# A change to a kernel

A Trainium2 kernel in Tile for eight cores. Each change is traced through the code before it is run; then its result is given, and at the end why.

## The inputs

From the reference program:

~~~python
D_MODEL = 2048
BATCH = 1
SEQ = 512
DEPTH = 1
D_MIX = D_MODEL
D_FOURIER = D_MIX // 2
N_FOURIER_GROUPS = 4
FOURIER_GROUP = D_FOURIER // N_FOURIER_GROUPS
D_MLSTM = D_MIX - D_FOURIER
N_MLSTM_HEADS = 4
HEAD_V = D_MLSTM // N_MLSTM_HEADS
HEAD_QK = HEAD_V // 2
D_QK = N_MLSTM_HEADS * HEAD_QK
N_GATES = 4 * N_MLSTM_HEADS
D_IN = D_FOURIER + 2 * D_QK + 2 * D_MLSTM + N_GATES
CHUNK = 64
D_FF = 5632
CONV_W = 3
N_MOD = 6
EPS = 1e-6
M_INIT = -1e30
kernel_name = "hybrid_fnet_mlstm_convffn_adaln_block"
_drawn_inputs = setup_float32
def setup_float32(seed: int = 0) -> dict:
    key = jax.random.key(0)
    ks = jax.random.split(key, 20)
    f32 = jnp.float32
    H = N_MLSTM_HEADS
    x = jax.random.normal(ks[0], (BATCH, SEQ, D_MODEL), f32)
    c = jax.random.normal(ks[1], (BATCH, D_MODEL), f32)
    w_ada = jax.random.normal(ks[2], (D_MODEL, N_MOD * D_MODEL), f32) * (0.5 * D_MODEL ** -0.5)
    b_ada = 0.02 * jax.random.normal(ks[3], (N_MOD * D_MODEL,), f32)
    norm1_w = 1.0 + 0.02 * jax.random.normal(ks[4], (D_MODEL,), f32)
    w_in = jax.random.normal(ks[5], (D_MODEL, D_IN), f32) * (D_MODEL ** -0.5)
    bi_f = -1.0 + 0.1 * jax.random.normal(ks[6], (H,), f32)
    bf_f = jnp.linspace(3.0, 6.0, H, dtype=f32) + 0.1 * jax.random.normal(ks[7], (H,), f32)
    bi_b = -1.0 + 0.1 * jax.random.normal(ks[8], (H,), f32)
    bf_b = jnp.linspace(3.0, 6.0, H, dtype=f32) + 0.1 * jax.random.normal(ks[9], (H,), f32)
    b_gates = jnp.concatenate([bi_f, bf_f, bi_b, bf_b])
    mlstm_norm_w = 1.0 + 0.02 * jax.random.normal(ks[10], (D_MLSTM,), f32)
    w_out = jax.random.normal(ks[11], (D_MIX, D_MODEL), f32) * (D_MIX ** -0.5)
    norm2_w = 1.0 + 0.02 * jax.random.normal(ks[12], (D_MODEL,), f32)
    w_up = jax.random.normal(ks[13], (D_MODEL, 2 * D_FF), f32) * (D_MODEL ** -0.5)
    w_conv = jax.random.normal(ks[14], (CONV_W, 2 * D_FF), f32) * (CONV_W ** -0.5)
    b_conv = 0.02 * jax.random.normal(ks[15], (2 * D_FF,), f32)
    w_down = jax.random.normal(ks[16], (D_FF, D_MODEL), f32) * (D_FF ** -0.5)
    norm_f_w = 1.0 + 0.02 * jax.random.normal(ks[17], (D_MODEL,), f32)
    return {"x": x, "c": c, "w_ada": w_ada, "b_ada": b_ada, "norm1_w": norm1_w,
            "w_in": w_in, "b_gates": b_gates, "mlstm_norm_w": mlstm_norm_w, "w_out": w_out,
            "norm2_w": norm2_w, "w_up": w_up, "w_conv": w_conv, "b_conv": b_conv,
            "w_down": w_down, "norm_f_w": norm_f_w}
def setup_float32(seed=0):
    import zlib
    import numpy as np
    out = dict(_drawn_inputs(seed))
    spreads = {}
    factors = {'norm1_w': 8.0, 'mlstm_norm_w': 27.951, 'norm2_w': 8.0, 'b_conv': 8.0, 'norm_f_w': 8.182}
    for name, (base, spread) in spreads.items():
        noise = np.random.default_rng([zlib.crc32(name.encode()), seed]).standard_normal(out[name].shape)
        drawn = base * np.exp(spread * noise) if base else spread * noise
        out[name] = __import__('jax').numpy.asarray(drawn.astype(out[name].dtype))
    for name, factor in factors.items():
        out[name] = (out[name] * factor).astype(out[name].dtype)
    return out
def setup_inputs():
    return {k: jnp.asarray(v).astype(jnp.bfloat16) for k, v in setup_float32(0).items()}
~~~

## The kernel

This version passes the check below. Parts that the changes do not touch are left out, as marked.

~~~python
import ml_dtypes
import numpy as np
import concourse.bass as bass
from concourse import mybir
BF = mybir.dt.bfloat16
F32 = mybir.dt.float32
ALU = mybir.AluOpType
ACT = mybir.ActivationFunctionType
GROUPS = [list(range(8))]
AXES = ("core_a", "core_b", "hbm")
EPS = 1e-6
P = 128
SEQ = 512
FF = 704
NCH = 11
def input_shard_spec():
    return {"w_out": (None, AXES), "w_down": (AXES, None)}
def _tables():
    t = np.arange(512)[:, None].astype(np.float64)
    s = np.arange(512)[None, :].astype(np.float64)
    ang = 2 * np.pi * ((t * s) % 512) / 512
    cs = np.concatenate([np.cos(ang)[:, 0:257], np.sin(ang)[:, 1:256]], axis=1)
# ... lines 23 to 38 left out
def kernel(tc, ins, outs):
# ... lines 40 to 43 left out
    d_f = nc.inline_tensor(f32t, "ktab_f")
    def allgather(dst, src, pat):
        with tc.collective(replica_groups=GROUPS, shared_outs=[dst], sems=1) as cc:
            (recv,) = cc.sems
            inc = cc.remote_dma_broadcast_einops(dst, src, remote_sem=recv, repeat=pat)
            cc.wait_inc(recv, inc, acquire=[dst])
    history = []
    small = []
    def load(out_, in_, depth=3, after=None):
        i = nc.sync.dma_start(out=out_, in_=in_)
        if after is not None:
            tc.add_manual_dep(
                getattr(i, "ins", i),
                after.name,
                mybir.DependencyInfo(mybir.DependencyClass.Sync, mybir.DependencyReason.DATA),
                reason="keeps the queues free for the exchange",
            )
        if len(history) >= depth:
            tc.add_manual_dep(
                getattr(i, "ins", i),
                history[-depth].name,
                mybir.DependencyInfo(mybir.DependencyClass.Sync, mybir.DependencyReason.DATA),
                reason="bounded load queue",
            )
        history.append(getattr(i, "ins", i))
        if small:
            o, s_ = small.pop(0)
            nc.sync.dma_start(out=o, in_=s_)
    def alltoall(dst, src, pat="R P S F -> S P R F"):
        with tc.collective(replica_groups=GROUPS, shared_outs=[dst], sems=1) as cc:
            (recv,) = cc.sems
            inc = cc.remote_dma_broadcast_einops(dst, src, remote_sem=recv, rearrange=pat)
            cc.wait_inc(recv, inc, acquire=[dst])
    ET = mybir.EngineType
# ... lines 78 to 83 left out
    ):
# ... lines 85 to 88 left out
        identb = kp.tile([P, 128], BF, name="identb")
        cst = kp.tile([P, 4, 512], BF, name="cst")
        cgsg = kp.tile([P, 2, 2, 256], BF, name="cgsg")
        ftab = kp.tile([P, 5, 128], F32, name="ftab")
        identf, tri_le, tri_ge = ftab[:, 0, :], ftab[:, 1, :], ftab[:, 2, :]
        ones_f = kp.tile([P, 128], F32, name="ones_f")
        ones_b = kp.tile([P, 128], BF, name="ones_b")
        eps_t = kp.tile([P, 1], F32, name="eps_t")
# ... lines 97 to 99 left out
        rt1 = kp.tile([46, 128], BF, name="rt1")
        rt2 = kp.tile([64, 128], BF, name="rt2")
        vec1 = kp.tile([P, 46], F32, name="vec1")
        vec2 = kp.tile([P, 4, NCH], F32, name="vec2")
        bg = kp.tile([P, 16], BF, name="bg")
        nfw = kp.tile([P, 256], BF, name="nfw")
        mnw = kp.tile([P, 128], BF, name="mnw")
        modv = kp.tile([P, 12], F32, name="modv")
        sc = kp.tile([P, 16, 2], BF, name="sc")
        scf = kp.tile([P, 16], F32, name="scf")
        wout = kp.tile([P, 16, 256], BF, name="wout")
        wcs = kp.tile([P, 8, 2, 256], BF, name="wcs")
        wup = kp.tile([P, 16, 1472], BF, name="wup")
        xq = kp.tile([P, 2, 8, 260], F32, name="xq")
        xo = kp.tile([P, 4, 256], BF, name="xo")
        xoT = kp.tile([P, 2, 512], BF, name="xoT")
# ... lines 116 to 129 left out
        with (
            tc.sbuf_pool(name="wada", bufs=2) as wap,
            tc.sbuf_pool(name="ph1", bufs=1) as p1,
        ):
            ada_tiles = {}
            ada_src = ins["w_ada"].rearrange("(k p) c -> p k c", p=128)
            def load_ada(i, n=4, pool=None, after=None):
                t = (pool or wap).tile([P, 16, 256], BF, name="wada")
                s = 16 // n
                for q in range(n):
                    load(
                        t[:, s * q : s * q + s, :],
                        ada_src[:, s * q : s * q + s, bass.ds(pid * 256 + i * 2048, 256)],
                        after=after if q == 0 else None,
                    )
                ada_tiles[i] = t
            def calc_ada(i):
                t = ada_tiles[i]
                ps = psm.tile([P, 2, 2], F32, name="sm")
# ... lines 149 to 160 left out
            wg = p1.tile([P, 16, 16], BF, name="wg")
            wqk = p1.tile([P, 16, 128], BF, name="wqk")
            wuvo = p1.tile([P, 16, 384], BF, name="wuvo")
            xT = p1.tile([P, 16, 512], BF, name="xT")
            pb = p1.tile([P, 4, 384], BF, name="pb")
            px_cm = tc.sbuf_pool(name="px", bufs=1)
            px = px_cm.__enter__()
            xts = []
            for i in range(4):
                if i == 2:
                    load_ada(0)
                    load_ada(1)
                xt = px.tile([P, 2048], BF, name=f"xt{i}")
                for q in range(2):
                    load(xt[:, q * 1024 : q * 1024 + 1024], ins["x"][0, i * 128 : i * 128 + 128, q * 1024 : q * 1024 + 1024])
                xts.append(xt)
            qbase = 1024 + (pid % 2) * 512 + (pid // 2) * 128
            for q in range(2):
                load(wqk[:, 8 * q : 8 * q + 8, :], wsrc[:, 8 * q : 8 * q + 8, bass.ds(qbase, 128)])
            load(wg[:], wsrc[:, :, 4096:4112])
            for q in range(2):
# ... lines 182 to 186 left out
                if q == 0:
                    load(ftab[:], d_f[:, :].rearrange("p (a c) -> p a c", a=5))
            load(cst[:], d_bf[:, 128 : 128 + 2048].rearrange("p (a c) -> p a c", a=4))
            small.append((mnw[:], ins["mlstm_norm_w"][bass.ds(pid * 128, 128)].unsqueeze(0).to_broadcast([P, 128])))
            small.append((nfw[:], ins["norm_f_w"][bass.ds(pid * 256, 256)].unsqueeze(0).to_broadcast([P, 256])))
            for q in range(4):
                src = ins["b_conv"] if q == 0 else ins["w_conv"][q - 1]
                r0 = q * NCH
                small.append((rt2[r0 : r0 + 5, :], src[bass.ds(pid * FF, 640)].rearrange("(m p) -> m p", p=128)))
                small.append((rt2[r0 + 5 : r0 + 6, 0:64], src[bass.ds(pid * FF + 640, 64)].unsqueeze(0)))
                small.append((rt2[r0 + 5 : r0 + 6, 64:128], src[bass.ds(pid * FF + 5632 + 640, 64)].unsqueeze(0)))
                small.append(
                    (rt2[r0 + 6 : r0 + 11, :], src[bass.ds(pid * FF + 5632, 640)].rearrange("(m p) -> m p", p=128))
                )
            def load_wout():
                for q in range(4):
                    load(wout[:, 4 * q : 4 * q + 4, :], ins["w_out"].rearrange("(k p) c -> p k c", p=128)[:, 4 * q : 4 * q + 4, :])
                load(cgsg[:], d_bf[:, 2176 : 2176 + 1024].rearrange("p (a t c) -> p a t c", a=2, t=2))
            upsrc = ins["w_up"].rearrange("(k p) c -> p k c", p=128)
            def load_up(c0, c1, after=None):
                for q in range(4):
                    for v in range(2):
                        load(
                            wup[:, 4 * q : 4 * q + 4, 768 * v + c0 : 768 * v + c1],
                            upsrc[:, 4 * q : 4 * q + 4, bass.ds(pid * FF + v * 5632 + c0, c1 - c0)],
                            after=after if q == 0 and v == 0 else None,
                        )
            tps = ptp.tile([P, 64], BF, name="tp")
            nc.tensor.transpose(tps[:, 0:46], rt1[:], identb[0:46, 0:46])
            nc.vector.tensor_copy(vec1[:], tps[:, 0:46])
            nc.scalar.activation(scf[:], vec1[:, 0:16], ACT.Silu)
# ... lines 218 to 220 left out
            rx = p1.tile([P, 4], F32, name="rx")
            g1 = p1.tile([P, 16], F32, name="g1")
            shl = p1.tile([P, 16, 2], BF, name="shl")
            wgf = p1.tile([P, 16, 16], F32, name="wgf")
            wg2 = p1.tile([P, 16, 32], BF, name="wg2")
            def x_tile(i):
                xt = xts[i]
                nc.scalar.activation(junk, xt[:], ACT.Square, accum_out=rx[:, i : i + 1])
                for hf in range(2):
                    tp = ptp.tile([P, 8, 128], BF, name="tp")
                    for k in range(8):
                        kk = hf * 8 + k
                        nc.tensor.transpose(tp[:, k, :], xt[:, kk * 128 : kk * 128 + 128], identb[:])
                    nc.vector.tensor_copy(xT[:, hf * 8 : hf * 8 + 8, i * 128 : i * 128 + 128], tp[:])
            x_tile(0)
            x_tile(1)
            wrm = kp.tile([P, 1], F32, name="wrm")
            nc.scalar.activation(wrm[:], eps_t[:], ACT.Sqrt)
            calc_ada(0)
            calc_ada(1)
# ... lines 241 to 243 left out
            mg = kp.tile([P, 8, 4], F32, name="mg")
            allgather(mg[:], modv[:, 0:4], "R p f -> S p R f")
            for i in range(4):
                nc.gpsimd.tensor_copy(xo[:, i, :], xts[i][:, bass.ds(pidg * 256, 256)])
            x_tile(2)
            nc.vector.scalar_tensor_tensor(
# ... lines 250 to 252 left out
                in1=vec1[:, 28:44].rearrange("p (r h) -> p r h", h=2),
                op0=ALU.add,
                op1=ALU.mult,
            )
# ... lines 257 to 260 left out
            px_cm.__exit__(None, None, None)
            pm_cm = tc.sbuf_pool(name="pm", bufs=1, reuse_waits="tile")
            pm_ = pm_cm.__enter__()
            qkh = p1.tile([P, 16, 128], BF, name="qkh")
            qkl = p1.tile([P, 16, 128], BF, name="qkl")
            def split(k0, k1):
                for k in range(k0, k1):
                    nc.scalar.mul(qkh[:, k, :], wqk[:, k, :], g1[:, k : k + 1])
                    nc.vector.scalar_tensor_tensor(
                        out=qkl[:, k, :], in0=wqk[:, k, :], scalar=g1[:, k : k + 1], in1=qkh[:, k, :], op0=ALU.mult, op1=ALU.subtract
                    )
            nc.vector.tensor_tensor(
# ... lines 273 to 276 left out
            split(0, 4)
            nc.scalar.activation(rx[:], rx[:], ACT.Sqrt, scale=1.0 / 2048, bias=eps_t[:])
            nc.vector.reciprocal(rx[:], rx[:])
            split(4, 8)
            rxd = pm_.tile([P, 4, 128], F32, name="nmd", bufs=2)
            for i in range(4):
                nc.vector.tensor_scalar(out=rxd[:, i, :], in0=identb[:], scalar1=rx[:, i : i + 1], scalar2=None, op0=ALU.mult)
            rxb = pm_.tile([P, 512], F32, name="rxb")
            split(8, 11)
            split(11, 16)
            sw = p1.tile([P, 4], F32, name="sw")
            gsh = p1.tile([P, 16], F32, name="gsh")
            gall = p1.tile([P, 4, 16], F32, name="gall")
            hdv = pidv // 2
            gsel = pm_.tile([P, 4, 4], F32, name="gsel")
            gI = [gsel[:, :, 0], gsel[:, :, 2]]
            fg = pm_.tile([P, 2, 4], F32, name="fg")
            lf = pm_.tile([P, 2, 4], F32, name="lf")
            ea = pm_.tile([P, 2, 4], F32, name="ea")
            def gates():
                pgs = psm.tile([P, 16], F32, name="sm")
                for e in range(2):
                    for k in range(16):
                        nc.tensor.matmul(
                            pgs[:],
                            lhsT=shl[:, k, e : e + 1].to_broadcast([P, 128]),
                            rhs=wg[:, k, :],
                            start=(e == 0 and k == 0),
                            stop=(e == 1 and k == 15),
                        )
                nc.vector.tensor_tensor(out=gsh[:], in0=pgs[:], in1=bg[:], op=ALU.add)
                pg = psm.tile([P, 4, 32], F32, name="sm")
                for i in range(4):
                    for k in range(16):
                        nc.tensor.matmul(
                            pg[:, i, :], lhsT=xT[:, k, i * 128 : i * 128 + 128], rhs=wg2[:, k, :], start=(k == 0), stop=(k == 15)
                        )
                nc.vector.tensor_copy(gall[:], pg[:, :, 0:16])
                nc.vector.tensor_tensor(out=gall[:], in0=gall[:], in1=pg[:, :, 16:32], op=ALU.add)
                nc.vector.tensor_tensor(out=gall[:], in0=gall[:], in1=rx[:].unsqueeze(2).to_broadcast([P, 4, 16]), op=ALU.mult)
                nc.vector.tensor_tensor(out=gall[:], in0=gall[:], in1=gsh[:].unsqueeze(1).to_broadcast([P, 4, 16]), op=ALU.add)
                nc.vector.tensor_copy(
                    gsel[:],
                    gall[:].rearrange("p i (j h) -> p i j h", h=4)[:, :, :, bass.ds(hdv, 1)].rearrange(
                        "p i j h -> p i (j h)"
                    ),
                )
                for d in range(2):
                    nc.vector.tensor_copy(fg[:, d, :], gsel[:, :, 1 + 2 * d])
            psw = None
            def shift_half(q):
                for m in range(3):
                    for k in range(8 * q, 8 * q + 8):
                        nc.tensor.matmul(
                            psw[:, q, m, :],
                            lhsT=wuvo[:, k, m * 128 : m * 128 + 128],
                            rhs=shl[:, k, :],
                            start=(k % 8 == 0),
                            stop=(k % 8 == 7),
                        )
            brow = p1.tile([P, 384], F32, name="brow")
            Fc = pm_.tile([P, 2, 4], F32, name="Fc")
            av = pm_.tile([P, 2, 4], F32, name="av")
            mrow = [pm_.tile([1, 512], F32, name=f"mrow{d}") for d in range(2)]
            emv = pm_.tile([P, 2, 4], F32, name="emv")
            nones = pm_.tile([1, 128], F32, name="nones")
            nc.vector.memset(nones[:], -1.0)
            Dm = [pm_.tile([P, 4, 512], BF, name=f"Dm{d}") for d in range(2)]
            zer = pm_.tile([P, 4], F32, name="zer")
            nc.vector.memset(zer[:], 0.0)
            ex = pm_.tile([P, 2, 4], F32, name="ex")
            vs = pm_.tile([P, 4, 128], BF, name="vs")
            def forget_sums():
                nc.vector.scalar_tensor_tensor(
                    out=lf[:], in0=fg[:], scalar=0.0, in1=ea[:], op0=ALU.min, op1=ALU.subtract
                )
                for d in range(2):
                    rev = slice(None) if d == 0 else slice(None, None, -1)
                    nc.vector.tensor_tensor_scan(
                        out=ex[:, d, rev],
                        data0=lf[:, d, rev],
                        data1=zer[:],
                        initial=0.0,
                        op0=ALU.add,
                        op1=ALU.add,
                    )
                nc.vector.tensor_tensor(out=ex[:], in0=ex[:], in1=lf[:], op=ALU.subtract)
                pf = psm.tile([P, 2, 4], F32, name="sm")
                for d, tri in enumerate((tri_le, tri_ge)):
                    nc.tensor.matmul(pf[:, d, :], lhsT=tri, rhs=lf[:, d, :], start=True, stop=False)
                    nc.tensor.matmul(pf[:, d, :], lhsT=ones_f[:], rhs=ex[:, d, :], start=False, stop=True)
                nc.vector.tensor_copy(Fc[:], pf[:])
                for d in range(2):
                    nc.vector.tensor_tensor(out=av[:, d, :], in0=gI[d], in1=Fc[:, d, :], op=ALU.subtract)
            def scan_rows(d):
                pr = ptp.tile([1, 512], F32, name="tp")
                for i in range(4):
                    nc.tensor.transpose(pr[0:1, i * 128 : i * 128 + 128], av[:, d, i : i + 1], identf)
                arow = pm_.tile([1, 512], F32, name="arow")
                nc.scalar.copy(arow[:], pr[:])
                rev = slice(None) if d == 0 else slice(None, None, -1)
                nc.vector.tensor_tensor_scan(
                    out=mrow[d][:, rev],
                    data0=arow[:, rev],
                    data1=arow[:, rev],
                    initial=-1e30,
                    op0=ALU.max,
                    op1=ALU.max,
                )
            def row_max(d):
                nmb = ptp.tile([P, 512], F32, name="tp")
                nc.tensor.matmul(nmb[:], lhsT=nones[:], rhs=mrow[d][:], start=True, stop=True)
                nmd = pm_.tile([P, 4, 128], F32, name="nmd", bufs=2)
                nmb4 = nmb[:].rearrange("p (i c) -> p i c", i=4)
                nc.vector.tensor_tensor(
                    out=nmd[:], in0=nmb4, in1=ftab[:, 3 + d, :].unsqueeze(1).to_broadcast([P, 4, 128]), op=ALU.add
                )
                for i in range(4):
                    lo, hi = ((i + 1) * 128, 512) if d == 0 else (0, i * 128)
                    if hi > lo:
                        nc.scalar.activation(Dm[d][:, i, lo:hi], nmb[:, lo:hi], ACT.Exp, bias=av[:, d, i : i + 1])
                    nc.scalar.activation(
                        Dm[d][:, i, i * 128 : i * 128 + 128], nmd[:, i, :], ACT.Exp, bias=av[:, d, i : i + 1]
                    )
                return nmb4
            def guard(d, nmb4):
                mdg = pm_.tile([P, 4, 128], F32, name="nmd", bufs=2)
                nc.vector.tensor_tensor(out=mdg[:], in0=nmb4, in1=identf.unsqueeze(1).to_broadcast([P, 4, 128]), op=ALU.mult)
                nc.vector.reduce_sum(emv[:, d, :], mdg[:], axis=mybir.AxisListType.X)
                nc.vector.tensor_tensor(out=emv[:, d, :], in0=emv[:, d, :], in1=Fc[:, d, :], op=ALU.subtract)
                nc.scalar.activation(emv[:, d, :], emv[:, d, :], ACT.Exp)
            def scale_v(k0, k1):
                for k in range(k0, k1):
                    nc.vector.tensor_scalar(
                        out=wuvo[:, k, :], in0=wuvo[:, k, :], scalar1=g1[:, k : k + 1], scalar2=None, op0=ALU.mult
                    )
            def scale_s(k0, k1):
                for k in range(k0, k1):
                    nc.scalar.mul(wuvo[:, k, :], wuvo[:, k, :], g1[:, k : k + 1])
            pq_ = pacc.tile([P, 512], F32, name="acc")
            for k in range(16):
                nc.tensor.matmul(pq_[:], lhsT=qkh[:, k, :], rhs=xT[:, k, :], start=(k == 0), stop=False)
                nc.tensor.matmul(pq_[:], lhsT=qkl[:, k, :], rhs=xT[:, k, :], start=False, stop=(k == 15))
                if k == 3:
                    psq = psm.tile([P, 2], F32, name="sm")
                    for kk in range(16):
                        nc.tensor.matmul(psq[:], lhsT=wqk[:, kk, :], rhs=shl[:, kk, :], start=(kk == 0), stop=(kk == 15))
                    nc.vector.tensor_copy(sw[:, 0:1], psq[:, 0:1])
                    nc.vector.tensor_tensor(out=sw[:, 0:1], in0=sw[:, 0:1], in1=psq[:, 1:2], op=ALU.add)
                if k == 4:
                    gates()
                    nc.scalar.activation(ea[:], fg[:], ACT.Abs)
                    nc.scalar.activation(ea[:], ea[:], ACT.Exp, scale=-1.0)
                    nc.scalar.activation(ea[:], ea[:], ACT.Ln, bias=1.0)
                    nc.scalar.activation(wrm[:], eps_t[:], ACT.Exp)
                if k == 6:
                    prx = ptp.tile([P, 512], F32, name="tp")
                    nc.tensor.matmul(prx[:], lhsT=ones_f[:], rhs=rxd[:].rearrange("p i c -> p (i c)"), start=True, stop=True)
                    nc.scalar.copy(rxb[:], prx[:])
                if k == 7:
                    for h in range(2):
                        tp = ptp.tile([P, 512], BF, name="tp")
                        for i in range(4):
                            nc.tensor.transpose(tp[:, i * 128 : i * 128 + 128], xo[:, i, h * 128 : h * 128 + 128], identb[:])
                        nc.scalar.copy(xoT[:, h, :], tp[:])
                if k == 9:
                    psw = psm.tile([P, 2, 3, 2], F32, name="sm")
                    shift_half(0)
                if k == 11:
                    forget_sums()
                if k == 12:
                    shift_half(1)
                    sw2 = p1.tile([P, 2, 3], F32, name="sw2")
                    nc.vector.reduce_sum(sw2[:], psw[:], axis=mybir.AxisListType.X)
                    nc.vector.tensor_tensor(out=sw[:, 1:4], in0=sw2[:, 0, :], in1=sw2[:, 1, :], op=ALU.add)
                    scale_v(0, 5)
                    scale_s(5, 7)
                if k == 13:
                    scan_rows(0)
                if k == 15:
                    scan_rows(1)
            qf = p1.tile([P, 512], F32, name="qf")
            qhl = p1.tile([P, 2, 512], BF, name="qhl")
            for c0 in (0, 256):
                cs_ = slice(c0, c0 + 256)
                nc.vector.tensor_tensor(out=qf[:, cs_], in0=pq_[:, cs_], in1=rxb[:, cs_], op=ALU.mult)
                nc.scalar.activation(qhl[:, 0, cs_], qf[:, cs_], ACT.Identity, bias=sw[:, 0:1])
            for c0 in (0, 256):
                cs_ = slice(c0, c0 + 256)
                nc.vector.scalar_tensor_tensor(
                    out=qhl[:, 1, cs_], in0=qf[:, cs_], scalar=sw[:, 0:1], in1=qhl[:, 0, cs_], op0=ALU.add, op1=ALU.subtract
                )
            qks = xq[:].rearrange("p n r f -> p (n r f)")[:, 0:4096].bitcast(BF).rearrange("p (r f) -> p r f", r=8)
            allgather(qks, qhl[:].rearrange("p a t -> p (a t)"), "R p f -> S p R f")
            scale_v(7, 10)
            scale_s(10, 13)
            scale_v(13, 16)
            dgbs = []
            for m in range(3):
                dgb = p1.tile([P, 128], BF, name=f"dgb{m}")
                nc.vector.tensor_scalar(out=dgb[:], in0=identb[:], scalar1=sw[:, m + 1 : m + 2], scalar2=None, op0=ALU.mult)
                dgbs.append(dgb)
            for i in range(4):
                pa = pacc.tile([P, 384], F32, name="acc")
                for k in range(16):
# ... lines 482 to 484 left out
                    if i == 0 and k == 10:
                        n0 = row_max(0)
                    if i == 1 and k == 2:
                        n1 = row_max(1)
                if i == 0:
                    pbr = ptp.tile([P, 384], F32, name="tp")
                    for m in range(3):
                        nc.tensor.matmul(pbr[:, m * 128 : m * 128 + 128], lhsT=ones_b[:], rhs=dgbs[m][:], start=True, stop=True)
                    nc.scalar.copy(brow[:], pbr[:])
                nc.vector.scalar_tensor_tensor(
                    out=pb[:, i, :], in0=pa[:], scalar=rx[:, i : i + 1], in1=brow[:], op0=ALU.mult, op1=ALU.add
                )
                if i == 1:
# ... lines 498 to 502 left out
                if i == 2:
                    qk = pm_.tile([P, 2, 2, 512], BF, name="qk")
                    hda = pida // 2
                    nc.scalar.copy(
                        qk[:, 1].rearrange("p b t -> p (b t)"),
                        qks.rearrange("p (g a) t -> p g a t", a=2)[:, bass.ds(hda, 1), 1, :].rearrange("p g t -> p (g t)"),
# ... lines 509 to 513 left out
            sh2 = kp.tile([P, 2], BF, name="sh2")
            sh2g = kp.tile([P, 8, 2], BF, name="sh2g")
            nc.vector.tensor_copy(vs[:], pb[:, :, 128:256])
            sgo = pm_.tile([P, 4, 128], F32, name="nmd", bufs=2)
            nc.scalar.activation(sgo[:], pb[:, :, 256:384], ACT.Tanh, scale=0.5)
            folds = {}
            def fold(r, engine):
                g, hf = r // 2, r % 2
                pw = (psm if r in (2, 3) else ptp).tile([P, 2, 256], F32, name="sm" if r in (2, 3) else "tp")
# ... lines 523 to 534 left out
            def fold_out(r, engine):
                if engine == "v":
                    nc.vector.tensor_copy(wcs[:, r], folds[r][:])
                else:
                    nc.scalar.copy(wcs[:, r], folds[r][:])
            Pm = Dm
            for i in range(4):
                if i == 2:
                    pf_ = ptp.tile([P, 512], F32, name="tp")
                    for t in range(4):
                        nc.tensor.matmul(pf_[:], lhsT=pb[:, t, 0:128], rhs=cst[:, t, :], start=(t == 0), stop=(t == 3))
                    fab = kp.tile([P, 512], BF, name="fab")
                    nc.scalar.copy(fab[:], pf_[:])
                    fabs = kp.tile([P, 8, 512], BF, name="fabs")
                    allgather(fabs[:], fab[:], "R p f -> S p R f")
                st = pacc.tile([P, 512], F32, name="acc")
# ... lines 551 to 570 left out
            def pv_lists(j):
                return ((0, list(range(0, j + 1))), (1, list(range(j, 4))))
            pden = psm.tile([P, 2, 4], F32, name="sm")
# ... lines 574 to 584 left out
            for j in range(4):
                pv = pacc.tile([P, 2, 128], F32, name="acc")
# ... lines 587 to 597 left out
            dn = pm_.tile([P, 2, 4], F32, name="dn")
# ... lines 599 to 601 left out
            hss = kp.tile([P, 4], F32, name="hss")
            hjk = pm_.tile([P, 128], BF, name="hjk")
            hfa = pm_.tile([P, 4, 128], F32, name="nmd", bufs=2)
# ... lines 605 to 617 left out
            hsg = kp.tile([P, 8, 4], F32, name="hsg")
# ... lines 619 to 621 left out
            hr = kp.tile([P, 4], F32, name="hr")
# ... lines 623 to 631 left out
            tph = psm.tile([P, 512], BF, name="sm")
            hsb = kp.tile([P, 512], BF, name="hsb")
            hgs = kp.tile([P, 8, 512], BF, name="hgs")
            for j in range(4):
                hg = pm_.tile([P, 128], BF, name="hg", bufs=2)
# ... lines 637 to 647 left out
            g2 = kp.tile([P, 2], F32, name="g2")
            gg = kp.tile([P, 2], F32, name="gg")
# ... lines 650 to 654 left out
        with tc.sbuf_pool(name="ph2", bufs=1, reuse_waits="tile") as p2:
            wdn = p2.tile([P, 6, 2048], BF, name="wdn")
            x1T = p2.tile([P, 2, 512], BF, name="x1T")
# ... lines 658 to 661 left out
            for n in range(2):
                ns = slice(n * 128, n * 128 + 128)
                pE = pacc.tile([P, 512], F32, name="acc")
                pO = pacc.tile([P, 512], F32, name="acc")
# ... lines 666 to 669 left out
                ev = pw.tile([P, 257], F32, name=f"ev{n}")
                nc.scalar.copy(ev[:], pE[:, 0:257])
                y = pw.tile([P, 512], F32, name=f"y{n}")
# ... lines 673 to 678 left out
                z_ = pw.tile([P, 512], F32, name=f"yg{n}")
# ... lines 680 to 682 left out
            tps = ptp.tile([P, 64], BF, name="tp")
# ... lines 684 to 686 left out
            ssq = p2.tile([P, 4], F32, name="ssq")
            ssg = p2.tile([P, 8, 4], F32, name="ssg")
# ... lines 689 to 694 left out
            with tc.collective(replica_groups=GROUPS, shared_outs=[xgs[0], xgs[1], ssg[:]], sems=3) as cc:
                incs = []
                for n in range(2):
                    ns = slice(n * 128, n * 128 + 128)
                    pm1 = pacc.tile([P, 512], F32, name="acc")
                    for r in range(8):
                        nc.tensor.matmul(pm1[:], lhsT=wout[:, 8 + r, ns], rhs=hgs[:, r, :], start=(r == 0), stop=(r == 7))
                    pay = pw.tile([P, 512], BF, name=f"pay{n}")
# ... lines 703 to 711 left out
                    sq = pw.tile([P, 512], BF, name=f"sq{n}")
                    nc.scalar.activation(sq[:], x1T[:, n, :], ACT.Square)
                    sqs.append(sq)
                pss = psm.tile([P, 4], F32, name="sm")
# ... lines 716 to 728 left out
            act = pt.tile([P, 6, 512], BF, name="act")
            nc.vector.memset(act[0:64, 5, :], 0.0)
            def up_w(k, m):
                if m < 5:
                    return wup[:, k, m * 128 : m * 128 + 128]
                if m > 5:
                    return wup[:, k, 768 + (m - 6) * 128 : 768 + (m - 5) * 128]
                return wup[:, k, 640:768]
            pbt = psm.tile([P, NCH], F32, name="sm")
            def beta(m):
                for k in range(16):
                    nc.tensor.matmul(
                        pbt[:, m : m + 1],
                        lhsT=up_w(k, m),
                        rhs=sh2g[:, k // 2, k % 2 : k % 2 + 1],
                        start=(k == 0),
                        stop=(k == 15),
                    )
            pus = {}
            up_last = [None]
            def up_mm(m, n):
                if m not in pus:
                    pus[m] = pacc.tile([P, 512], F32, name="acc")
                for r in range(8):
                    up_last[0] = nc.tensor.matmul(
                        pus[m][:], lhsT=up_w(2 * r + n, m), rhs=xgs[n][:, r, :], start=(n == 0 and r == 0), stop=(n == 1 and r == 7)
                    )
            first = (0, 6, 1, 7)
            cb = p2.tile([P, NCH], F32, name="cb")
            z = p2.tile([P, NCH, 514], BF, name="z")
            nc.vector.tensor_add(cb[:], vec2[:, 1, :], vec2[:, 2, :])
            nc.vector.tensor_add(cb[:], cb[:], vec2[:, 3, :])
            def conv_consts(ranges):
                for a, b in ranges:
                    for m in range(a, b):
                        beta(m)
                for a, b in ranges:
                    nc.vector.tensor_tensor(out=cb[:, a:b], in0=cb[:, a:b], in1=pbt[:, a:b], op=ALU.mult)
                    nc.vector.tensor_add(cb[:, a:b], cb[:, a:b], vec2[:, 0, a:b])
                    nc.scalar.mul(z[:, a:b, 0:514:513], pbt[:, a:b].unsqueeze(2).to_broadcast([P, b - a, 2]), -1.0)
# ... lines 769 to 771 left out
            def load_down(after):
                nc.gpsimd.memset(wdn[0:64, 5, :], 0.0)
                for k in range(5):
                    for q in range(2):
                        load(
                            wdn[:, k, q * 1024 : q * 1024 + 1024],
                            ins["w_down"][k * 128 : k * 128 + 128, q * 1024 : q * 1024 + 1024],
                            after=after if k == 0 and q == 0 else None,
                        )
                load(wdn[64:128, 5, :], ins["w_down"][640:704, :])
            r2 = p2.tile([P, 4], F32, name="r2")
# ... lines 783 to 785 left out
            dg2 = p2.tile([P, 4, 128], F32, name="dg2")
            for i in range(4):
                nc.vector.tensor_scalar(out=dg2[:, i, :], in0=identf, scalar1=r2[:, i : i + 1], scalar2=None, op0=ALU.mult)
            r2b = p2.tile([P, 512], F32, name="r2b")
            def unpack(m):
                nc.vector.tensor_tensor(out=z[:, m, 1:513], in0=pus[m][:], in1=r2b[:], op=ALU.mult)
            def conv(m):
                t1 = pt.tile([P, 512], F32, name="t1", bufs=2)
# ... lines 794 to 799 left out
                u = pt.tile([P, 512], BF, name="u", bufs=2)
# ... lines 801 to 805 left out
            def finish_tile(m):
                u = conv(m)
                if m < 5:
                    sil[m] = pt.tile([P, 512], BF, name="sa", bufs=2)
                    nc.scalar.activation(sil[m][:], u[:], ACT.Silu)
                elif m == 5:
                    s5 = pt.tile([P, 512], BF, name="sa", bufs=2)
                    nc.scalar.activation(s5[64:128, :], u[0:64, :], ACT.Silu)
                    nc.vector.tensor_tensor(out=act[64:128, 5, :], in0=s5[64:128, :], in1=u[64:128, :], op=ALU.mult)
                else:
                    nc.vector.tensor_tensor(out=act[:, m - 6, :], in0=sil[m - 6][:], in1=u[:], op=ALU.mult)
            for x, m in enumerate(first):
                up_mm(m, 1)
                if x == 0:
                    prb = ptp.tile([P, 512], F32, name="tp")
# ... lines 821 to 825 left out
                    for q in range(2):
                        t = pt.tile([P, 8, 256], BF, name="stg", bufs=2)
# ... lines 828 to 839 left out
            x1t = p2.tile([P, 4, 256], BF, name="x1t")
            for n in range(2):
                tp = ptp.tile([P, 512], BF, name="tp")
# ... lines 843 to 845 left out
            g2r = p2.tile([P, 256], F32, name="g2r")
            def gate2_row():
                calc_ada(5)
                pgr = psm.tile([P, 256], F32, name="sm")
                for h in range(2):
                    dg = p2.tile([P, 128], F32, name=f"dg{h}")
                    nc.vector.tensor_scalar(
                        out=dg[:], in0=identf, scalar1=modv[:, 10 + h : 11 + h], scalar2=None, op0=ALU.mult
                    )
                    nc.tensor.matmul(pgr[:, h * 128 : h * 128 + 128], lhsT=ones_f[:], rhs=dg[:], start=True, stop=True)
                nc.scalar.copy(g2r[:], pgr[:])
# ... lines 857 to 874 left out
            def down_mm(i, pd, c, ks, first_, last_):
                for n, k in enumerate(ks):
                    nc.tensor.matmul(
                        pd[:],
                        lhsT=act[:, k, i * 128 : i * 128 + 128],
                        rhs=wdn[:, k, c * 512 : c * 512 + 512],
                        start=(first_ and n == 0),
                        stop=(last_ and n == len(ks) - 1),
                    )
            def down_evac(i, pd, c):
                dst = stgs[i][:, 2 * c : 2 * c + 2, :].rearrange("p s c -> p (s c)")
                if c != 3:
                    nc.scalar.copy(dst, pd[:])
                else:
                    nc.vector.tensor_copy(dst, pd[:])
            def exchange(i):
                rst = pt.tile([P, 8, 256], BF, name="rst", bufs=2)
                alltoall(rst[:], stgs[i][:])
                return rst
            def reduce(i, rst):
                if i == 3:
                    pq = psm.tile([P, 256], F32, name="sm")
                    for r in range(8):
                        nc.tensor.matmul(pq[:], lhsT=identb[:], rhs=rst[:, r, :], start=(r == 0), stop=(r == 7))
                else:
                    ta = pt.tile([P, 512], F32, name="t1", bufs=2)
                    tb = pt.tile([P, 512], F32, name="t1", bufs=2)
# ... lines 902 to 908 left out
                x2 = pt.tile([P, 256], F32, name="x2", bufs=2)
                nc.vector.tensor_tensor(out=x2[:], in0=(pq[:] if i == 3 else pq), in1=g2r[:], op=ALU.mult)
                nc.vector.tensor_tensor(out=x2[:], in0=x2[:], in1=x1t[:, i, :], op=ALU.add)
                fp = pt.tile([P, 129], F32, name="fp", bufs=2)
                jk = pt.tile([P, 256], BF, name="jk", bufs=2)
                fss = pt.tile([P, 1], F32, name="fss", bufs=2)
# ... lines 915 to 918 left out
            def gather(i, fp):
                fr = pt.tile([P, 8, 129], F32, name="fr", bufs=2)
                allgather(fr[:], fp[:], "R p f -> S p R f")
                return fr
            def emit(i, fr):
                rr = pt.tile([P, 1], F32, name="rr", bufs=2)
                nc.vector.reduce_sum(
                    rr[:], fr[:, :, 128:129].rearrange("p r o -> p (r o)"), axis=mybir.AxisListType.X
                )
                nc.scalar.activation(rr[:], rr[:], ACT.Sqrt, scale=1.0 / 2048, bias=eps_t[:])
                nc.vector.reciprocal(rr[:], rr[:])
                ot = pt.tile([P, 8, 256], BF, name="ot", bufs=2)
                nc.vector.tensor_scalar(out=ot[:], in0=fr[:, :, 0:128].bitcast(BF), scalar1=rr[:], scalar2=None, op0=ALU.mult)
                nc.sync.dma_start(
                    out=out[0, i * 128 : i * 128 + 128, :], in_=ot[:].rearrange("p r c -> p (r c)")
                )
            early = (0, 1, 2, 3, 5)
            rst = fr = None
            for i in range(4):
                stgs[i] = pt.tile([P, 8, 256], BF, name="stg", bufs=2)
                if i == 0:
                    pds = [pacc.tile([P, 512], F32, name="acc") for c in range(4)]
# ... lines 941 to 945 left out
                else:
                    for c in range(4):
                        pd = pacc.tile([P, 512], F32, name="acc")
# ... lines 949 to 961 left out
~~~

## The check

Each version is built for the chip and then run in the instruction-level simulator with its race detector on. The run must end, and the outputs must be finite and agree with the reference within bounds. A version can fail by a data race, a semaphore race, a deadlock, NaN or inf, wrong values, a read of memory that it has not written, or a refusal by the build. The simulator fills memory that was never written with NaN and refuses most reads of bytes that still belong to an earlier tile. Tile gives a tile its slot at its first write; tiles of one tag take their slots in the order in which the code first writes them, while other ready work may be reordered; a deadlock over slots is found when the kernel is built.

## Change 1, to the kernel above

~~~diff
--- before.py
+++ after.py
@@ -184,7 +184,7 @@
                         wuvo[:, 8 * q : 8 * q + 8, b * 128 : b * 128 + 128],
                         wsrc[:, 8 * q : 8 * q + 8, bass.ds(pid * 128 + c0, 128)],
                     )
-                if q == 0:
+                if q == 1:
                     load(ftab[:], d_f[:, :].rearrange("p (a c) -> p a c", a=5))
             load(cst[:], d_bf[:, 128 : 128 + 2048].rearrange("p (a c) -> p a c", a=4))
             small.append((mnw[:], ins["mlstm_norm_w"][bass.ds(pid * 128, 128)].unsqueeze(0).to_broadcast([P, 128])))
@@ -232,6 +232,10 @@
                         kk = hf * 8 + k
                         nc.tensor.transpose(tp[:, k, :], xt[:, kk * 128 : kk * 128 + 128], identb[:])
                     nc.vector.tensor_copy(xT[:, hf * 8 : hf * 8 + 8, i * 128 : i * 128 + 128], tp[:])
+            def warm(n, src):
+                t = pacc.tile([P, 512], F32, name="acc")
+                for _ in range(n):
+                    nc.tensor.matmul(t[:], lhsT=identb[:], rhs=src, start=True, stop=True)
             x_tile(0)
             x_tile(1)
             wrm = kp.tile([P, 1], F32, name="wrm")
@@ -258,6 +262,7 @@
             nc.vector.tensor_copy(shv[:, :, :, 0], mg[:, :, 0:2])
             nc.vector.tensor_tensor(out=shv[:, :, :, 1], in0=mg[:, :, 0:2], in1=shv[:, :, :, 0], op=ALU.subtract)
             x_tile(3)
+            warm(4, xts[0][:, 0:512])
             px_cm.__exit__(None, None, None)
             pm_cm = tc.sbuf_pool(name="pm", bufs=1, reuse_waits="tile")
             pm_ = pm_cm.__enter__()
@@ -269,20 +274,20 @@
                     nc.vector.scalar_tensor_tensor(
                         out=qkl[:, k, :], in0=wqk[:, k, :], scalar=g1[:, k : k + 1], in1=qkh[:, k, :], op0=ALU.mult, op1=ALU.subtract
                     )
+            split(0, 4)
+            nc.scalar.activation(rx[:], rx[:], ACT.Sqrt, scale=1.0 / 2048, bias=eps_t[:])
+            nc.vector.reciprocal(rx[:], rx[:])
+            split(4, 8)
             nc.vector.tensor_tensor(
                 out=wgf[:], in0=wg[:], in1=g1[:].unsqueeze(2).to_broadcast([P, 16, 16]), op=ALU.mult
             )
             nc.vector.tensor_copy(wg2[:, :, 0:16], wgf[:])
             nc.vector.tensor_tensor(out=wg2[:, :, 16:32], in0=wgf[:], in1=wg2[:, :, 0:16], op=ALU.subtract)
-            split(0, 4)
-            nc.scalar.activation(rx[:], rx[:], ACT.Sqrt, scale=1.0 / 2048, bias=eps_t[:])
-            nc.vector.reciprocal(rx[:], rx[:])
-            split(4, 8)
+            rxb = pm_.tile([P, 512], F32, name="rxb")
+            split(8, 11)
             rxd = pm_.tile([P, 4, 128], F32, name="nmd", bufs=2)
             for i in range(4):
                 nc.vector.tensor_scalar(out=rxd[:, i, :], in0=identb[:], scalar1=rx[:, i : i + 1], scalar2=None, op0=ALU.mult)
-            rxb = pm_.tile([P, 512], F32, name="rxb")
-            split(8, 11)
             split(11, 16)
             sw = p1.tile([P, 4], F32, name="sw")
             gsh = p1.tile([P, 16], F32, name="gsh")
@@ -423,38 +428,17 @@
                         nc.tensor.matmul(psq[:], lhsT=wqk[:, kk, :], rhs=shl[:, kk, :], start=(kk == 0), stop=(kk == 15))
                     nc.vector.tensor_copy(sw[:, 0:1], psq[:, 0:1])
                     nc.vector.tensor_tensor(out=sw[:, 0:1], in0=sw[:, 0:1], in1=psq[:, 1:2], op=ALU.add)
-                if k == 4:
+                if k == 9:
                     gates()
-                    nc.scalar.activation(ea[:], fg[:], ACT.Abs)
-                    nc.scalar.activation(ea[:], ea[:], ACT.Exp, scale=-1.0)
-                    nc.scalar.activation(ea[:], ea[:], ACT.Ln, bias=1.0)
-                    nc.scalar.activation(wrm[:], eps_t[:], ACT.Exp)
-                if k == 6:
+                if k == 12:
                     prx = ptp.tile([P, 512], F32, name="tp")
                     nc.tensor.matmul(prx[:], lhsT=ones_f[:], rhs=rxd[:].rearrange("p i c -> p (i c)"), start=True, stop=True)
                     nc.scalar.copy(rxb[:], prx[:])
-                if k == 7:
-                    for h in range(2):
-                        tp = ptp.tile([P, 512], BF, name="tp")
-                        for i in range(4):
-                            nc.tensor.transpose(tp[:, i * 128 : i * 128 + 128], xo[:, i, h * 128 : h * 128 + 128], identb[:])
-                        nc.scalar.copy(xoT[:, h, :], tp[:])
-                if k == 9:
+                if k == 13:
                     psw = psm.tile([P, 2, 3, 2], F32, name="sm")
                     shift_half(0)
-                if k == 11:
-                    forget_sums()
-                if k == 12:
-                    shift_half(1)
-                    sw2 = p1.tile([P, 2, 3], F32, name="sw2")
-                    nc.vector.reduce_sum(sw2[:], psw[:], axis=mybir.AxisListType.X)
-                    nc.vector.tensor_tensor(out=sw[:, 1:4], in0=sw2[:, 0, :], in1=sw2[:, 1, :], op=ALU.add)
                     scale_v(0, 5)
-                    scale_s(5, 7)
-                if k == 13:
-                    scan_rows(0)
-                if k == 15:
-                    scan_rows(1)
+                    scale_s(5, 8)
             qf = p1.tile([P, 512], F32, name="qf")
             qhl = p1.tile([P, 2, 512], BF, name="qhl")
             for c0 in (0, 256):
@@ -468,23 +452,42 @@
                 )
             qks = xq[:].rearrange("p n r f -> p (n r f)")[:, 0:4096].bitcast(BF).rearrange("p (r f) -> p r f", r=8)
             allgather(qks, qhl[:].rearrange("p a t -> p (a t)"), "R p f -> S p R f")
-            scale_v(7, 10)
-            scale_s(10, 13)
-            scale_v(13, 16)
-            dgbs = []
-            for m in range(3):
-                dgb = p1.tile([P, 128], BF, name=f"dgb{m}")
-                nc.vector.tensor_scalar(out=dgb[:], in0=identb[:], scalar1=sw[:, m + 1 : m + 2], scalar2=None, op0=ALU.mult)
-                dgbs.append(dgb)
             for i in range(4):
                 pa = pacc.tile([P, 384], F32, name="acc")
                 for k in range(16):
                     nc.tensor.matmul(
                         pa[:], lhsT=xT[:, k, i * 128 : i * 128 + 128], rhs=wuvo[:, k, :], start=(k == 0), stop=(k == 15)
                     )
-                    if i == 0 and k == 10:
+                    if i == 0 and k == 7:
+                        shift_half(1)
+                        scale_v(8, 13)
+                        scale_s(13, 16)
+                        sw2 = p1.tile([P, 2, 3], F32, name="sw2")
+                        nc.vector.reduce_sum(sw2[:], psw[:], axis=mybir.AxisListType.X)
+                        nc.vector.tensor_tensor(out=sw[:, 1:4], in0=sw2[:, 0, :], in1=sw2[:, 1, :], op=ALU.add)
+                        nc.scalar.activation(ea[:], fg[:], ACT.Abs)
+                        nc.scalar.activation(ea[:], ea[:], ACT.Exp, scale=-1.0)
+                        nc.scalar.activation(ea[:], ea[:], ACT.Ln, bias=1.0)
+                        nc.scalar.activation(wrm[:], eps_t[:], ACT.Exp)
+                        for h in range(2):
+                            tp = ptp.tile([P, 512], BF, name="tp")
+                            for t in range(4):
+                                nc.tensor.transpose(tp[:, t * 128 : t * 128 + 128], xo[:, t, h * 128 : h * 128 + 128], identb[:])
+                            nc.vector.tensor_copy(xoT[:, h, :], tp[:])
+                        dgbs = []
+                        for m in range(3):
+                            dgb = p1.tile([P, 128], BF, name=f"dgb{m}")
+                            nc.vector.tensor_scalar(out=dgb[:], in0=identb[:], scalar1=sw[:, m + 1 : m + 2], scalar2=None, op0=ALU.mult)
+                            dgbs.append(dgb)
+                    if i == 1 and k == 6:
+                        forget_sums()
+                    if i == 1 and k == 13:
+                        scan_rows(0)
+                    if i == 2 and k == 2:
+                        scan_rows(1)
+                    if i == 2 and k == 8:
                         n0 = row_max(0)
-                    if i == 1 and k == 2:
+                    if i == 3 and k == 0:
                         n1 = row_max(1)
                 if i == 0:
                     pbr = ptp.tile([P, 384], F32, name="tp")
@@ -494,7 +497,7 @@
                 nc.vector.scalar_tensor_tensor(
                     out=pb[:, i, :], in0=pa[:], scalar=rx[:, i : i + 1], in1=brow[:], op0=ALU.mult, op1=ALU.add
                 )
-                if i == 1:
+                if i == 3:
                     guard(0, n0)
                     guard(1, n1)
                 if i == 0:
~~~

### Trace

1. The hunks in order.
- ftab load moves from `q == 0` to `q == 1`: load queue order.
- `warm(n, src)` is new: tag "acc", lhsT identb.
- `warm(4, xts[0][:, 0:512])` runs before px exits.
- The wgf/wg2 block moves behind split(4, 8); rxb's tile() call moves up and rxd goes behind split(8, 11).
- In the pq_ loop: gates at 9, prx at 12, psw plus shift_half(0) at 13, with `scale_v(0, 5)` and `scale_s(5, 8)`. The ea chain, xoT, forget_sums, shift_half(1) and the scans leave it.
- In the pa loop: shift_half(1), scales of 8 to 15, sw2, ea, xoT and dgbs at i=0, k=7; forget_sums at 1/6; scans at 1/13 and 2/2; row_max at 2/8 and 3/0.
- guard moves from i=1 to i=3.

2. ftab. The loop is `for q in range(2)`, so the load is still traced exactly once. `load` chains to `history[-depth]`, always an earlier entry, so the new order makes no cycle. One pop of `small` per load is unchanged in number. The printed readers of ftab (identf, tri_le, tri_ge, the masks) are all traced after the loop. Closed by `if q == 1:`.

3. warm. Output t is [128, 512] fp32 = 2048 bytes, one PSUM bank; lhsT is identb [128,128] and rhs [128,512], both bf16 in SBUF. Legal: the Trainium skill gives 512 fp32 output columns as the limit of one matmul. Four matmuls, each start and stop, write the same bank; nothing reads it. The skill states that matmuls start and complete in program order, so the writes do not conflict.
Who writes xts[0]? Its two loads, of 1024 columns each, before x_tile(0) reads it. identb already feeds those transposes.
Can pm_ overwrite xts[0] while warm reads? warm is traced before `px_cm.__exit__`, so its reads are accessors on which xts[0]'s release depends, and the first writers of the pm_ tiles on its bytes wait for that release. The tag's next tile is pq_; t's release depends only on its own matmuls, which wait on nothing later. No hang.

4. The split region. wgf reads wg and g1; wg2 reads wgf, in the same internal order as before. The consumer is gates, at k=9, later. rx: Sqrt in place, then reciprocal, then rxd four times; rxd follows split(8, 11), behind the reciprocal. The rxb tile() call writes nothing; its first write is the copy at k=12, and its first read is the qf multiply after the loop. Tag "nmd", bufs 2, keeps its write order: rxd, nmd0, nmd1, mdg0, mdg1, sgo, hfa.

5. Is wuvo scaled before a raw read? Raw readers are shift_half(0) (k 0..7) and shift_half(1) (k 8..15). At pq_ k=13: shift_half(0), then scale_v 0..4 and scale_s 5..7. At pa i=0, matmuls k=0..7 read scaled slices. The block after k=7 traces shift_half(1) on raw 8..15, then `scale_v(8, 13)` and `scale_s(13, 16)`. Matmul k=8 follows. The union is 0-4, 5-7, 8-12, 13-15: sixteen slices, once each. i=1 to 3 read only scaled ones. Writes wait for the PE reads, and k=8 waits for its scale; the PE reaches shift_half(1) without needing anything after it, so there is no cycle.

6. Do start flags disturb open groups? pq_ or pa is open while shift_half, the transposes, pf, pr and nmb run. The skill says a first matmul clears the bits of its own 2 KiB bank only; live PSUM tiles occupy separate padded banks. Inside psw, each of the six column pairs opens and closes before the next opens: start at k%8==0, stop at k%8==7. Data of closed pairs stays, so psw[:, 0] survives shift_half(1). reduce_sum comes after both halves: all 12 columns are written.

7. Could tag "sm" lock? Write order is now psq, pgs, pg, psw, pf. psw lives from pq_ k=13 to pa i=0, k=7, and no printed sm tile is first written between. Before, pf was first written while psw was still awaiting shift_half(1); the new overlap is smaller. pgs and pg are drained by VectorE reads that do not depend on psw.

8. Could tag "tp" lock? Order: prx, the two xoT tiles, pbr, pr0, pr1, nmb0, nmb1. nmb0 is held from i=2, k=8 to guard at i=3, and nmb1 from i=3, k=0. Between them come pa matmuls and the i=2 block, whose printed lines allocate only qk from pm_; lines 509 to 513 are left out. Guard follows the pb evacuation of i=3 and precedes fold's tiles. Two live at once is what the old order also had (n0 with pbr, then n0 with n1), so the number of slots needed does not rise. mdg0 waits for nmd0's Exp activations, which wait on nmb0 and av, all earlier. No cycle.

9. Chain of the gates. gates at k=9 writes gsel and fg. ea: Abs, Exp, Ln at i=0, k=7, reading fg. forget_sums at i=1, k=6 reads fg, ea, zer, and writes lf, ex, Fc, av. scan_rows(0) at 1/13 and scan_rows(1) at 2/2 read av and write arow and mrow; the second arow waits for the first scan. row_max(0) at 2/8 reads mrow[0] and av; row_max(1) at 3/0 likewise with 1. guard reads n0, n1 and Fc, and all are bound by i=3. emv is next needed after the loop, and Dm is read through `Pm = Dm` after it too.

10. sw and dgbs. sw[:, 0:1] is written at pq_ k=3, before qhl reads it. Columns 1..3 are written at i=0, k=7, then the three dgb tiles read them, then pbr after the i=0 matmuls. Good.

11. xoT now leaves PSUM through VectorE: `nc.vector.tensor_copy(xoT[:, h, :], tp[:])`, bf16 PSUM read to SBUF, one PSUM tensor input; the skill allows any dtype on reads. Each tp is 512 bf16, transposes fill all four 128-column blocks, and pairs are aligned with unit step. xo was filled by GpSimd before the px exit. No printed line reads xoT between the old and new places.

12. Do the Python names collide? The transposes now loop over t, leaving the outer i intact; m and h are not live in the pa loop, and helper functions have local k. `xo[:, t, ...]` uses the new index. The closure of shift_half sees psw as bound at k=13. prx reads rxd at k=12 with ones_f, shapes as before.

13. Every moved producer still precedes its consumer, and the tag orders hold. The riskiest new access is the scaling of wuvo 8..15 inside an open pa group; it is closed by shift_half(1) being traced before `scale_v(8, 13)` and by k=8 being traced after `scale_s(13, 16)`. The extra hold of nmb0 over the left-out lines is the remaining doubt. The forecast is a pass.

Verdict before the run: it passes the check (chance of passing: 92 in 100).

### Result

The version passed the check.

## Why change 1 passed

A near version read memory that it had not written, or went out of bounds:

~~~text
concourse.bass_interp.WorkerFailure: Worker process crashed during simulation: 1 (exit code 1), 2 (exit code 1), 3 (exit code 1), 4 (exit code 1), 5 (exit code 1), 6 (exit code 1), 7 (exit code 1), 8 (exit code 1)
Worker 1 raised RuntimeError: Attempt to read data for sbuf tensor sw_457 (id: 53) accessed memory that's uninitialized
(The other workers' errors are in this exception's `raised`, and on stderr.)
~~~

From that version to this one:

~~~diff
--- before.py
+++ after.py
@@ -475,9 +475,9 @@
                                 nc.tensor.transpose(tp[:, t * 128 : t * 128 + 128], xo[:, t, h * 128 : h * 128 + 128], identb[:])
                             nc.vector.tensor_copy(xoT[:, h, :], tp[:])
-                    dgbs = []
-                    for m in range(3):
-                        dgb = p1.tile([P, 128], BF, name=f"dgb{m}")
-                        nc.vector.tensor_scalar(out=dgb[:], in0=identb[:], scalar1=sw[:, m + 1 : m + 2], scalar2=None, op0=ALU.mult)
-                        dgbs.append(dgb)
+                        dgbs = []
+                        for m in range(3):
+                            dgb = p1.tile([P, 128], BF, name=f"dgb{m}")
+                            nc.vector.tensor_scalar(out=dgb[:], in0=identb[:], scalar1=sw[:, m + 1 : m + 2], scalar2=None, op0=ALU.mult)
+                            dgbs.append(dgb)
                     if i == 1 and k == 6:
                         forget_sums()
~~~

The easiest place to break was `sw`. Columns 1 to 3 now get their values only inside `if i == 0 and k == 7:`, from `nc.vector.tensor_tensor(out=sw[:, 1:4], ...)`; before that only `sw[:, 0:1]` is written, at `k == 3` of the `pq_` loop.

The `dgb` tiles read `sw[:, m + 1 : m + 2]`. In this version `dgbs = []` and its loop stand in the same `if`, below that write, so they are built once, and the matmuls into `pbr` use them after the sixteen matmuls of i = 0.

In the near version the same lines sat one level out, in the body of `for k in range(16)`. They were then traced on every trip, first at i = 0, k = 0, when columns 1 to 3 had no writer yet. The message names uninitialized `sw_457`, which fits; the reading instruction is not named, but is likely the `tensor_scalar` into `dgb0`, which reads column 1.

The rule is the checker's, shown by the message for `sw_457`: a read of unwritten bytes like this one stops the run. Tile takes its dependencies from the traced order, so a write traced later cannot supply an earlier read.

The raw `wuvo` slices hold likewise: `shift_half(1)` is traced before `scale_v(8, 13)` and `scale_s(13, 16)`, and matmul k = 8 after both.

On a chip. No chip run of this version is shown, and a pass in the simulator leaves that open.

The trace in hindsight. The forecast was right. Step 10 decided it: columns 1 to 3 are written at i = 0, k = 7, and the three `dgb` tiles read them afterwards. It did not say that the nesting inside the `if` is what keeps that order, and step 13 ranked the `wuvo` scaling as riskier. 

The pass settles, for the build and simulator, the doubt in step 8 about holding `nmb0` until the guard at i = 3. That step rested partly on left-out lines of the i == 2 block. The pass also confirms there that `warm` reads `xts[0]` in time, as step 3 argued.

To carry over. When a block moves into a condition inside a loop, check the nesting of each moved line: if the condition first holds on a later trip, a reader left one level out is traced on the first trip, before the conditional write that supplies it.
